# A change to a kernel

A Trainium2 kernel in raw Bass. Each change is traced through the code before it is run; then its result is given, and at the end why.

## The inputs

From the reference program:

~~~python
D_MODEL = 1024
BATCH = 1
SEQ = 256
DEPTH = 2
HEAD_DIM = 64
N_HEADS = D_MODEL // HEAD_DIM
D_MIX = N_HEADS * HEAD_DIM
H_A = N_HEADS // 2
H_B = N_HEADS - H_A
H_C = N_HEADS // 2
H_D = N_HEADS - H_C
D_FF = 256 * ((8 * D_MODEL + 3 * 256 - 1) // (3 * 256))
FFN_RES_WEIGHT = 0.5
Q_BLOCK = 128
MOBA_BLOCK = 256
MOBA_TOPK = 3
MOBA_Q_BLOCK = 64
DILATED_BRANCHES = ((128, 1), (512, 4), (2048, 16))
ROPE_THETA = 10000.0
RMS_EPS = 1e-6
N_EVEN = (DEPTH + 1) // 2
N_ODD = DEPTH // 2
DEPTH_2 = 1
NORM_EPS = 1e-6
PLE_DIM = 256
RW_HEADS = 8
RW_HEAD_DIM = 64
RW_WIDTH = RW_HEADS * RW_HEAD_DIM
RW_DECAY_LORA = 64
RW_ICLR_LORA = 64
RW_GATE_LORA = 128
RW_GN_EPS = 64e-5
RW_COLS = 3 * RW_WIDTH + 2 * RW_DECAY_LORA + 2 * RW_ICLR_LORA + RW_GATE_LORA
MLA_HEADS = 8
MLA_NOPE_DIM = 64
MLA_ROPE_DIM = 32
MLA_V_DIM = 64
MLA_QK_DIM = MLA_NOPE_DIM + MLA_ROPE_DIM
MLA_Q_RANK = 256
MLA_KV_RANK = 128
MLA_COLS = MLA_Q_RANK + MLA_KV_RANK + MLA_ROPE_DIM
N_BRANCHES = 2
def setup_inputs(seed=0):
    out = dict(first_inputs(seed))
    for name, value in second_inputs(seed + 1).items():
        if name != "x":
            out[name + "_2"] = value
    return out
def setup_inputs(seed=0):
    import zlib
    import numpy as np
    out = dict(_drawn_inputs(seed))
    spreads = {}
    factors = {'norm_ffn1': 2.891,
     'g_q_b': 7.936,
     'g_k_b': 8.0,
     'b_f': 3.716,
     'g_q_c': 6.557,
     'g_k_c': 6.888,
     'g_q_d': 8.0,
     'g_k_d': 8.0,
     'norm_ffn2': 3.442,
     'rw_w2_2': 64.0,
     'rw_a0_2': 3.967,
     'rw_k_k_2': 28.072,
     'rw_k_a_2': 8.646,
     'rw_gn_w_2': 26.584,
     'rw_gn_b_2': 64.0,
     'mla_g_qa_2': 8.0,
     'mla_g_kva_2': 5.497,
     'g_ple_2': 63.96,
     'rw_r_k_2': 5.367,
     'g_ffn_2': 8.0,
     'peer_u_2': 2.873}
    for name, (base, spread) in spreads.items():
        noise = np.random.default_rng([zlib.crc32(name.encode()), seed]).standard_normal(out[name].shape)
        drawn = base * np.exp(spread * noise) if base else spread * noise
        out[name] = __import__('jax').numpy.asarray(drawn.astype(out[name].dtype))
    for name, factor in factors.items():
        out[name] = (out[name] * factor).astype(out[name].dtype)
    return out
~~~

## The kernel

This version passes the check below. Parts that the changes do not touch are left out, as marked.

~~~python
from contextlib import ExitStack
import concourse.bass as bass
import numpy as np
from concourse import mybir
F32 = mybir.dt.float32
U32 = mybir.dt.uint32
F32R = mybir.dt.float32r
I32 = mybir.dt.int32
ACT = mybir.ActivationFunctionType
ALU = mybir.AluOpType
AX = mybir.AxisListType
P = 128
T = 256
D = 1024
KC = D // P
HD = 64
# ... lines 17 to 19 left out
EPS = 1e-6
N_KEYS = 128
NEG = -1.0e30
DECAY = float(np.exp(-0.5))
GN_EPS = 64e-5
# ... lines 25 to 32 left out
    VEC[_name] = _n
    _n += _w
NVEC = _n
CON = {}
_n = 0
# ... lines 38 to 44 stand in the diff
NCON = _n
NFIRST = CON["ident"]
def constants():
    c = np.zeros((P, NCON), np.float32)
    def put(name, value):
        value = np.asarray(value, np.float32)
        c[: value.shape[0], CON[name] : CON[name] + value.shape[1]] = value
    i = np.arange(P)
    row, col = i[:, None], i[None, :]
    put("ident", row == col)
    put("ones", np.ones((P, P)))
    put("heads", (row // HD) == (col // HD))
    put("suffix", -8.0 * (row >= col))
    put("after", -8.0 * np.ones((P, P)))
    tri = np.where(col <= row, 0.0, NEG)
    put("causal", np.concatenate([tri, np.zeros((P, P)), tri], 1))
    def branches(dist):
        n = ((dist >= 0) & (dist <= 128)).astype(int) + ((dist >= 0) & (dist % 4 == 0)) + ((dist >= 0) & (dist % 16 == 0))
        return np.where(n > 0, 8.0 * np.log(np.maximum(n, 1)), NEG)
    put("dilated", np.concatenate([branches(row - col), branches(128 + row - col), branches(row - col)], 1))
    inv = (1.0 / (np.float32(10000.0) ** (np.arange(0, HD, 2, dtype=np.float32) / np.float32(HD)))).astype(np.float32)
    ang = (np.arange(T, dtype=np.float32)[:, None] * inv[None, :]).astype(np.float32).astype(np.float64)
    put("cos", np.tile(np.cos(ang).T, (4, 1)))
    put("sin", np.tile(np.sin(ang).T, (4, 1)))
    turn = np.zeros((P, P))
    for h in (0, HD):
        for j in range(32):
            turn[h + 32 + j, h + j] = -1.0
            turn[h + j, h + 32 + j] = 1.0
    put("turn", turn)
    turn = np.zeros((P, 32))
    for j in range(16):
        turn[64 + 16 + j, j] = -1.0
# ... lines 78 to 90 stand in the diff
    put("inv", v)
    put("eps", np.tile(np.array([[EPS, GN_EPS, 1e-24, 0.0]]), (P, 1)))
    put("count", np.tile(np.arange(16)[None, :], (P, 1)))
    put("one", np.ones((P, 1)))
    return c
def pack_vectors(inputs):
    v = np.zeros((P, NVEC), np.float32)
    for name, at in VEC.items():
        a = np.asarray(inputs[name])
        if name.startswith("g_") and a.size == HD:
            v[:HD, at : at + 1] = a.reshape(HD, 1)
            v[HD:, at : at + 1] = a.reshape(HD, 1)
# ... lines 103 to 106 left out
def build(nc, A, out):
    ctx = ExitStack()
    with ctx:
        sb = lambda name, shape, dt=F32: ctx.enter_context(nc.sbuf_tensor(name + "_sb", shape, dt))
        sem = lambda name: ctx.enter_context(nc.semaphore(name))
# ... lines 112 to 118 left out
        con = sb("con", [P, NCON])
# ... lines 120 to 128 left out
        bank = [ctx.enter_context(nc.psum_tensor(f"bank{b}", [P, 512], F32)) for b in range(8)]
        def view(at, *shape, dt=None):
            n = int(np.prod(shape))
            assert at + n <= ARENA
            v = arena[:, at : at + n]
            if dt is not None:
                v = v.bitcast(dt)
            names = "abcde"[: len(shape)]
            if len(shape) == 1:
                return v
            return v.rearrange(f"p ({' '.join(names)}) -> p {' '.join(names)}", **{n_: s for n_, s in zip(names[1:], shape[1:])})
        C = lambda name, w, off=0: con[:, CON[name] + off : CON[name] + off + w]
        V = lambda name, c=0: vec[:, VEC[name] + c : VEC[name] + c + 1]
        ident = C("ident", P)
# ... lines 143 to 149 left out
        full = [sem(f"bank{b}_full") for b in range(8)]
# ... lines 151 to 153 left out
        def S(name):
            if name not in named:
                named[name] = sem(name)
            return named[name]
# ... lines 158 to 185 left out
        fill_of, fills = {}, [0] * 8
        def plan(label, b):
            fills[b] += 1
            assert label not in fill_of, label
            fill_of[label] = (b, fills[b])
        def fill_begin(pe, label):
            b, n = fill_of[label]
            if n > 1:
                pe.wait_ge(free[b], n - 1)
            return bank[b]
        def fill_end(ins, label):
            ins.then_inc(full[fill_of[label][0]], 1)
        def take(eng, label):
            b, n = fill_of[label]
            eng.wait_ge(full[b], n)
            return bank[b]
        def give(ins, label):
            ins.then_inc(free[fill_of[label][0]], 1)
        def filled(eng, label):
            b, n = fill_of[label]
            eng.wait_ge(full[b], n)
        def emptied(eng, label):
            b, n = fill_of[label]
            eng.wait_ge(free[b], n)
# ... lines 210 to 335 left out
        VM = view(19744, 2, 8, HD + 1)
# ... lines 337 to 346 left out
        AR = view(9984, 8, 2, 2, P)
# ... lines 348 to 352 left out
        KD = view(24320, 8, T)
        KK = view(26368, 4, T)
        G2 = [sgate, hT]
        VTM = view(27392, 2, 512)
        BTM = sq[:, 0:4, :].rearrange("p a b -> p (a b)").rearrange("p (d n) -> p d n", d=2)
# ... lines 358 to 366 stand in the diff
        UU = [view(26880 + 128 * u, P) for u in range(4)]
        ST = view(1024, 8, P)
        LORA = [view(8960, 512), view(9472, 512), view(27648, 512)]
        MG = view(9984, 8, T)
        MT = view(12032, 8, T)
        WAVES = [(0, 0), (1, 1), (0, 1), (1, 0)]
        HTOK = view(0, 2, D)
        SC = [view(2048, 16, P), view(4096, 16, P)]
        QP = view(6144, 4, T)
        ACC = [view(6144, D), view(2048, D)]
# ... lines 377 to 391 left out
        RINV = view(10624, 16)
        EIDX = view(10640, 2, P, dt=U32)
        DOTS = view(10896, 2, P)
        WT = view(11152, 2, P)
        PEX = view(11408, 2, P)
# ... lines 397 to 403 stand in the diff
        UNITS = [(tb, h) for tb in range(2) for h in range(8)]
        FIRST_HEADS = 6
        PIN = view(25216, 2, T)
        KEYS = view(25728, 16, P)
# ... lines 408 to 452 left out
        for w in range(4):
            for u in range(4):
                for e in range(2):
                    plan(("gram", w, u, e), 4 * e + u)
            for l in range(7):
                for u in range(4):
                    plan(("W", w, l, u), u)
# ... lines 460 to 467 stand in the diff
                plan(("O", w, u), u)
            if w < 2:
                for u in range(4):
                    plan(("ST", w, u), 4 + u)
        for j in range(2):
# ... lines 473 to 505 left out
        def _(sp):
# ... lines 507 to 511 left out
            def ffn(f):
                gate, up, down = ffn_w[f]
                def part(kind, g, i=0):
                    k = at["ffn", f] + place(kind, g)
                    n0 = i * 512 + g * 256
                    if kind == "down":
                        fetch(k, slot(k, 2, D), down[bass.ds(n0, 256), :].rearrange("(k p) n -> p k n", p=P), i)
# ... lines 519 to 545 left out
            cols = [(256 * s, 256 * s + 256) for s in range(9)] + [(2304, 2336)]
# ... lines 547 to 569 left out
        def _(pe):
            owed = [0]
            owed_pairs = [0]
            def mm(dst, lhsT, rhs, start, stop_, loose=False):
                return pe.matmul(dst, lhsT, rhs, start=start, stop=stop_, skip_group_check=loose)
# ... lines 575 to 595 left out
            def ffn(f, n):
                base, base_s = CHUNKS * f, SPLIT0["ffn", f]
                def gate_up(c, i):
# ... lines 599 to 601 left out
                    for j, kind in enumerate(("gate", "up")):
# ... lines 603 to 605 left out
                        lo = wlo(kind, g).rearrange("p (k n) -> p k n", k=KC)
                        cols = slice(s * P, (s + 1) * P)
# ... lines 608 to 617 left out
                def down(c, i):
# ... lines 619 to 623 left out
                    lo = wlo("down", g).rearrange("p (k n) -> p k n", k=2)[:, c % 2, :]
                    for m in range(KC):
                        cols = slice(m * P, (m + 1) * P)
# ... lines 627 to 736 left out
            def stick_scores(p):
# ... lines 738 to 740 left out
                for e in range(2):
                    q, k = head(QK, 0, 2 * p + e), head(QK, 8, 2 * p + e)
                    mm(b[e][:, T : T + P], k[:, P:T], q[:, P:T], False, False, loose=True).then_inc(S("z_ready"), 1)
# ... lines 744 to 776 left out
            def layer(l):
# ... lines 778 to 780 left out
                for s in range(QKV_SLOTS):
# ... lines 782 to 784 left out
                    for half, label in enumerate(chunks_of(l, s)):
                        b = fill_begin(pe, label)
                        cols = slice(half * P, (half + 1) * P)
# ... lines 788 to 908 left out
            def recurrence():
# ... lines 910 to 912 left out
                for d in range(2):
                    for hp in range(4):
                        for j, name in enumerate(("lw", "la")):
# ... lines 916 to 923 left out
                for j in range(2):
                    b = fill_begin(pe, ("kkss", j))
                    pe.wait_ge(S("kksq_ready"), 1)
                    fill_end(mm(b[:, 0:512], C("heads", P), sq[:, 2 * j : 2 * j + 2, :].rearrange("p a b -> p (a b)"), True, True),
                             ("kkss", j))
                for j in range(4):
                    c, half = j // 2, j % 2
                    b = fill_begin(pe, ("vtm", j))
                    for i in range(2):
                        ins = pe.transpose(b[:, i * P : (i + 1) * P], US[:, 8 + 2 * half + i, c * P : (c + 1) * P], ident)
# ... lines 934 to 936 left out
                for j in range(8):
                    d = j // 4
                    b = fill_begin(pe, ("bkt", j))
                    pe.transpose(b[:, 0:P], BT[:, j, d, :], ident)
                    fill_end(pe.transpose(b[:, P : 2 * P], KT[:, j, d, :], ident), ("bkt", j))
                pe.wait_ge(S("bonus_in_ready"), 4)
                for j in range(2):
                    b = fill_begin(pe, ("bonus", j))
                    fill_end(mm(b[:, 0:512], C("heads", P), US[:, 4 + 2 * j : 6 + 2 * j, :].rearrange("p a b -> p (a b)"), True, True),
# ... lines 946 to 951 left out
                for w, (d, c) in enumerate(WAVES):
                    for u in range(4):
                        j = 4 * d + u
                        for e in range(2):
                            ps = slice(64 * e, 64 * e + 64)
                            b = fill_begin(pe, ("gram", w, u, e))
# ... lines 958 to 1001 stand in the diff
                        b = fill_begin(pe, ("O", w, u))
                        emptied(pe, ("U", w, u))
                        if w >= 2:
                            mm(b[:, 0:P], ST[:, j, :], AR[:, j, c, 1, :], True, False, loose=True)
                        for e in range(2):
                            o = b[64 * e : 64 * e + 64, 0:P]
                            mm(o, VTM[:, c, u * P + e * HD : u * P + (e + 1) * HD], M4[u][:, e, 3, :], w < 2, False, loose=w >= 2)
                            ins = mm(o, UU[u][:, e * HD : (e + 1) * HD], M4[u][:, e, 1, :], False, True, loose=w >= 2)
                        fill_end(ins, ("O", w, u))
                    if w < 2:
                        for u in range(4):
                            b = fill_begin(pe, ("ST", w, u))
                            for e in range(2):
                                ps = slice(64 * e, 64 * e + 64)
                                cols = slice(u * P + e * HD, u * P + (e + 1) * HD)
                                mm(b[ps, 0:HD], BTM[:, d, cols], UU[u][:, e * HD : (e + 1) * HD], True, False)
                                ins = mm(b[ps, 0:HD], KTM[:, d, cols], VTM[:, c, cols], False, True)
                            fill_end(ins, ("ST", w, u))
                for name in ("gmean", "gvar"):
                    for j in range(2):
# ... lines 1022 to 1028 left out
                        fill_end(mm(b[:, 0:512], C("heads", P), src[:, 2 * j : 2 * j + 2, :].rearrange("p a b -> p (a b)"), True, True),
# ... lines 1030 to 1159 left out
        def _(act):
            chain = Chain(act_done)
            act.dma_start(xT[:, :, :], rows(A["xT"])).then_inc(loaded_x, 16)
            act.dma_start(con[:, 0:NFIRST], A["con"][:, 0:NFIRST]).then_inc(loaded_c, 16)
# ... lines 1164 to 1167 left out
            def high(f, kind, g, i=0):
# ... lines 1169 to 1173 left out
                act.activation(whi(kind, g), ring[:, k % RING, :], ACT.Copy).then_inc(hi_ready, 1)
            def high_qkv(l, s):
# ... lines 1176 to 1179 left out
                act.activation(qhi(s), ring[:, k % RING, :], ACT.Copy).then_inc(hi_ready, 1)
            def norm(n):
# ... lines 1182 to 1197 left out
                if n <= 5:
                    for k in range(KC):
                        act.wait_ge(S("xraw_ready"), KC * n + k + 1)
                        act.activation(xh[:, k, :], sq[:, k, :], ACT.Copy).then_inc(xh_ready, 1)
            def ffn(f):
# ... lines 1203 to 1207 left out
                if f == 0:
                    act.dma_start(con[:, NFIRST:NCON], A["con"][:, NFIRST:NCON]).then_inc(S("masks_loaded"), 16)
                    act.dma_start(WF, rows(A["w_in_cd"][0])[:, :, 3 * D : 3 * D + 8]).then_inc(S("wf_loaded"), 16)
                    act.dma_start(small[0:8, 40:41], A["b_f"].rearrange("a n -> n a")).then_inc(S("bf_loaded"), 16)
                act.preload_act_table(ACT.Silu)
                def chunk(c, i=0):
# ... lines 1214 to 1216 left out
                    act.activation(HH[:, c % 2, :], hT[:, c % 2, :], ACT.Copy).then_inc(hh_ready, 1)
# ... lines 1218 to 1254 left out
            def stick_keep(p):
                zl = [ZL[2 * (p % 2) + e] for e in range(2)]
                for e in range(2):
                    act.wait_ge(S("z_ready"), 2 * p + e + 1)
                    act.activation(zl[e], bank[fill_of["z", 0, p, e][0]][:, 0:384], ACT.Abs).then_inc(S("abs_ready"), 1)
# ... lines 1260 to 1262 left out
                for e in range(2):
                    act.wait_ge(S("zexp_ready"), 2 * p + e + 1)
                    act.activation(zl[e], zl[e], ACT.Ln, bias=C("one", 1)).then_inc(S("ln_ready"), 1)
# ... lines 1266 to 1269 left out
            def layer(l):
# ... lines 1271 to 1300 left out
                if l == 1:
# ... lines 1302 to 1305 left out
                    act.activation(FG[0:8, 0, :], FG[0:8, 0, :], ACT.Ln, bias=C("one", 1)[0:8, :]).then_inc(S("fln_ready"), 1)
# ... lines 1307 to 1334 left out
            def gates(first, last):
                for m in range(first, last):
                    b = take(act, ("gate", m))
                    give(act.activation(GATES[:, m, :], b[:, 0:T], ACT.Copy), ("gate", m))
            def latent():
# ... lines 1340 to 1349 left out
                for h in range(8):
                    b = take(act, ("mq", h))
                    give(act.activation(QM[0:96, h, :], b[0:96, 0:T], ACT.Copy), ("mq", h))
                for h in range(8):
                    b = take(act, ("mk", h))
                    give(act.activation(KM[0:64, h, :], b[0:64, 0:T], ACT.Copy), ("mk", h))
# ... lines 1356 to 1358 left out
            def recurrence():
# ... lines 1360 to 1371 left out
                for hp in range(4):
                    b = take(act, ("lg", hp))
                    give(act.activation(G2[hp // 2][:, hp % 2, :], b[:, 0:T], ACT.Copy), ("lg", hp))
# ... lines 1375 to 1382 left out
                for d, (q, q_in, s) in enumerate(((CF, CE, 1.0), (CE, CF, -1.0))):
                    js = slice(4 * d, 4 * d + 4)
                    act.activation(BT[:, js, :, :], q[:, js, :, :], ACT.Exp, scale=-s).then_inc(S("expd_ready"), 1)
                    act.activation(AR[:, js, :, 0, :], q_in[:, js, :, :], ACT.Exp, scale=s).then_inc(S("expd_ready"), 1)
                    act.activation(AR[:, js, :, 1, :], q[:, js, :, :], ACT.Exp, scale=s).then_inc(S("expd_ready"), 1)
                act.activation(SSC, SSC, ACT.Exp).then_inc(S("carry_ready"), 1)
                gates(8, 16)
# ... lines 1390 to 1403 stand in the diff
                for j in range(2):
                    emptied(act, ("gmean", j))
                act.activation(sq[:, 0:4, :], YR, ACT.Square).then_inc(S("ysq_ready"), 1)
                for j in range(2):
                    b = take(act, ("gvar", j))
                    give(act.activation(sq[:, 4 + 2 * j : 6 + 2 * j, :].rearrange("p a b -> p (a b)"), b[:, 0:512], ACT.Sqrt,
                                        bias=eps(1), scale=1.0 / HD), ("gvar", j))
                for m in range(8):
                    b = take(act, ("br", 1, m))
                    give(act.activation(MT[:, m, :], b[:, 0:T], ACT.Copy), ("br", 1, m))
                act.dma_start(PIN, rows(A["pT"])).then_inc(S("p_loaded"), 16)
                act.dma_start(KEYS, A["sub_keys_t"].rearrange("h d k -> d h k")).then_inc(S("keys_loaded"), 16)
            def experts():
                def head_out(h):
                    for m in (2 * h, 2 * h + 1):
                        b = take(act, ("pq", m))
                        give(act.activation(QP[:, m % 4, :], b[:, 0:T], ACT.Copy), ("pq", m))
                    b = take(act, ("sc", h))
                    sc = b[:, 0:512].rearrange("p (t c k) -> p t c k", t=2, c=2)
                    act.activation(SC[0][:, 2 * h : 2 * h + 2, :], sc[:, 0, :, :], ACT.Copy)
                    give(act.activation(SC[1][:, 2 * h : 2 * h + 2, :], sc[:, 1, :, :], ACT.Copy), ("sc", h))
                for h in range(FIRST_HEADS):
                    head_out(h)
                    if h == 0:
                        for j in range(4):
                            b = take(act, ("htok", j))
                            give(act.activation(HTOK[:, j // 2, (j % 2) * 512 : (j % 2 + 1) * 512], b[:, 0:512], ACT.Copy), ("htok", j))
                for u, (tb, h) in enumerate(UNITS):
                    es = slice(16 * h, 16 * h + 16)
# ... lines 1433 to 1440 left out
                    for e in range(16):
# ... lines 1442 to 1444 left out
                        act.activation(DG[n % ND], ident, ACT.Copy, scale=WT[:, tb, 16 * h + e : 16 * h + e + 1]).then_inc(S("diag_ready"), 1)
                    if u == 0:
                        for m in range(FIRST_HEADS, 8):
                            head_out(m)
                        for m in range(8):
                            b = take(act, ("pp", m))
                            give(act.activation(PLE[:, m, :], b[:, 0:T], ACT.Copy), ("pp", m))
                    if h == 7:
                        act.wait_ge(S("v_used"), 128 * (tb + 1))
                        for half in range(2):
                            act.activation(ACC[tb][:, 512 * half : 512 * half + 512], bank[2 * tb + half][:, :],
                                           ACT.Copy).then_inc(S("sums_out"), 1)
# ... lines 1457 to 1478 left out
        def _(dve):
# ... lines 1480 to 1512 left out
            def ffn(f):
# ... lines 1514 to 1533 left out
                for m in range(4):
                    dve.wait_ge(y_ready, 4 * f + m + 1)
                    xs = xT[:, 2 * m : 2 * m + 2, :].rearrange("p a b -> p (a b)")
                    dve.scalar_tensor_tensor(out=xs, in0=bank[m][:, :], scalar=0.5, in1=xs, op0=ALU.mult,
                                             op1=ALU.add).then_inc(x_ready, 1)
# ... lines 1539 to 1543 left out
            def soft_max(l, i):
                for e in range(2):
# ... lines 1546 to 1554 left out
                    mask = C("dilated" if l == 1 and i < 4 else "causal", 384)
# ... lines 1556 to 1583 left out
            def stick_sum(p):
                for e in range(2):
# ... lines 1586 to 1588 left out
                    dve.tensor_tensor(ZL[j], ZL[j], ZR[j], ALU.add).then_inc(S("softplus_ready"), 1)
# ... lines 1590 to 1592 left out
            def layer(l):
# ... lines 1594 to 1604 left out
                def turn(i):
# ... lines 1606 to 1616 left out
                    dve.tensor_tensor(qk, qk, rot, ALU.add).then_inc(S("rope_ready"), 1)
                for s in range(QKV_SLOTS):
                    if s < 4:
                        for _, _, j in chunks_of(l, s):
# ... lines 1621 to 1623 left out
                            if j == 0:
                                dve.memset(VT[:, :, :, HD:], 1.0).then_inc(S("ones_ready"), 1)
# ... lines 1626 to 1656 left out
            def second_in():
# ... lines 1658 to 1660 left out
                for g in range(3):
# ... lines 1662 to 1667 left out
                    for m in range(5 * g, 5 * g + 5):
                        dve.scalar_tensor_tensor(out=US[:, m, :], in0=US[:, m, :], scalar=V("rw_mu_2", m),
                                                 in1=U0[:, m, 1 : T + 1], op0=ALU.mult, op1=ALU.add).then_inc(S("shifted"), 1)
            def latent():
# ... lines 1672 to 1674 left out
                link(dve.tensor_scalar(POSF[r, :], POSF[r, :], C("inv", 1)[r, :], None, ALU.mult))
                whole, hi, lo = 12582912.0, 6.28125, 0.0019353071795864769
# ... lines 1677 to 1693 left out
                for j in range(2):
                    b = take(dve, ("mv", j))
                    give(dve.tensor_copy(VM[:, j, :, 0:HD], b[:, 0:512].rearrange("p (a c) -> p a c", a=8)), ("mv", j))
                    if j == 0:
                        dve.memset(VM[:, :, :, HD:], 1.0).then_inc(S("ones_ready"), 1)
# ... lines 1699 to 1708 left out
                dve.tensor_tensor(QM[r, :, :], QM[r, :, :], TMPM[r, :, :], ALU.add).then_inc(S("mrope_ready"), 1)
# ... lines 1710 to 1714 left out
                dve.tensor_tensor(KM[r, :, :], KR[r, :].unsqueeze(1).broadcast_to([32, 8, T]),
                                  POSF[r, :].unsqueeze(1).broadcast_to([32, 8, T]), ALU.add).then_inc(S("mrope_ready"), 1)
                soft(2, 4)
            def recurrence():
# ... lines 1719 to 1723 left out
                for j in range(8):
                    for c in range(2):
                        ins = dve.tensor_tensor_scan(CF[:, j, c, :], C("ones", P), CE[:, j, c, :], 0.0, ALU.mult, ALU.add)
# ... lines 1727 to 1730 left out
                for buf in (CF, CE):
                    ins = dve.tensor_tensor(buf, buf, REF.unsqueeze(3).broadcast_to([P, 8, 2, P]), ALU.subtract)
                link(ins)
                dve.tensor_tensor(SSC, CF[:, :, 0, P - 1], REF[:, :, 1], ALU.add).then_inc(S("decay_ready"), 1)
# ... lines 1735 to 1748 left out
                for d in range(2):
                    js = slice(4 * d, 4 * d + 4)
# ... lines 1751 to 1753 left out
                    dve.tensor_tensor(AR[:, js, :, 0, :], AR[:, js, :, 0, :], kk4, ALU.mult)
                    dve.tensor_tensor(AR[:, js, :, 1, :], AR[:, js, :, 1, :], r4, ALU.mult).then_inc(S("ar_ready"), 1)
# ... lines 1756 to 1759 left out
                for j in range(4):
                    b = take(dve, ("vtm", j))
                    give(dve.tensor_copy(VTM[:, j // 2, (j % 2) * T : (j % 2 + 1) * T], b[:, 0:T]), ("vtm", j))
# ... lines 1763 to 1767 left out
                for j in range(2):
                    b = take(dve, ("bonus", j))
                    give(dve.tensor_tensor(flat(US[:, 2 * j : 2 * j + 2, :]), b[:, 0:512], flat(US[:, 8 + 2 * j : 10 + 2 * j, :]),
                                           ALU.mult), ("bonus", j))
                for j in range(2):
# ... lines 1773 to 1779 stand in the diff
                        for e in range(2):
                            b = take(dve, ("gram", w, u, e))
                            give(dve.tensor_tensor(M4[u][:, e, :, :].rearrange("p (k a) t -> p k a t", k=2),
                                                   b[:, 0:512].rearrange("p (k a t) -> p k a t", k=2, a=2), seen, ALU.mult),
                                 ("gram", w, u, e))
# ... lines 1785 to 1801 stand in the diff
                        if w < 2:
                            ins = dve.tensor_copy(y, b[:, 0:P])
                        else:
                            ins = dve.tensor_tensor(y, y, b[:, 0:P], ALU.add)
                        give(ins, ("O", w, u))
                    if w < 2:
                        for u in range(4):
                            j = 4 * d + u
                            b = take(dve, ("ST", w, u))
                            for e in range(2):
                                ps = slice(64 * e, 64 * e + 64)
                                ins = dve.tensor_scalar(ST[ps, j, ps], b[ps, 0:HD], SSC[ps, j : j + 1], None, ALU.mult)
                            give(ins, ("ST", w, u))
                for j in range(2):
# ... lines 1816 to 1819 left out
                    give(dve.scalar_tensor_tensor(out=ys, in0=b[:, 0:512], scalar=-1.0 / HD, in1=ys, op0=ALU.mult, op1=ALU.add),
# ... lines 1821 to 1825 left out
                for hp in range(4):
                    ins = dve.tensor_scalar(YR[:, hp, :], YR[:, hp, :], V("rw_gn_w_2", hp), V("rw_gn_b_2", hp), ALU.mult, ALU.add)
                link(ins)
                link(dve.tensor_tensor(YR, YR, US[:, 0:4, :], ALU.add))
# ... lines 1830 to 1833 left out
            def branches_out():
# ... lines 1835 to 1838 left out
                for m in range(8):
# ... lines 1840 to 1842 left out
                    dve.tensor_tensor(MG[:, m, :], MG[:, m, :], MT[:, m, :], ALU.add).then_inc(S("merged"), 1)
                residual(("y", 2))
            def top16(scores, scratch, vals, idx):
                n = len(scores)
                for r in range(2):
                    src = scratch if r else scores
                    lo = slice(8 * r, 8 * r + 8)
                    for j in range(n):
                        ins = dve.max(vals[j][:, lo], src[j])
# ... lines 1852 to 1861 left out
            def best_sums(tb, heads):
# ... lines 1863 to 1876 left out
                count = C("count", 16).unsqueeze(1).broadcast_to([P, 16, 16])
# ... lines 1878 to 1956 left out
        def _(pool):
# ... lines 1958 to 1985 left out
            for j in range(8):
                emptied(pool, ("la", j // 4, j % 4))
                link(pool.tensor_scalar(KD[:, j, :], RATE[:, j, :], 1.0, V("rw_k_a_2", j % 4), ALU.subtract, ALU.mult))
                link(pool.tensor_scalar(KD[:, j, :], KD[:, j, :], 1.0, None, ALU.add))
                pool.tensor_tensor(KD[:, j, :], KD[:, j, :], US[:, 4 + j % 4, :], ALU.mult).then_inc(S("kd_ready"), 1)
            pool.wait_ge(S("kd_ready"), 8)
            pool.wait_ge(S("kk_ready"), 4)
            link(pool.tensor_tensor(US[:, 4:8, :], KD[:, 0:4, :], KD[:, 4:8, :], ALU.add))
            for hp in range(4):
# ... lines 1995 to 2012 stand in the diff
                if n >= len(row):
                    pool.wait_ge(S(used), n - len(row) + 1)
                pool.indirect_dma_start(out=row[n % len(row)], out_offset=None, in_=A[table][0],
                                        in_offset=bass.IndirectOffsetOnAxis(ap=EIDX[:, tb, 16 * h + e : 16 * h + e + 1], axis=0))\
                    .then_inc(S(f"{loaded}{n % len(row)}_loaded"), 16)
# ... lines 2018 to 2025 left out
def kernel(**inputs):
# ... lines 2027 to 2029 left out
    take = lambda name: np.ascontiguousarray(np.asarray(inputs[name]))
    arrays["xT"] = np.ascontiguousarray(take("x")[0].T)
    arrays["pT"] = np.ascontiguousarray(take("p_2")[0, 0].T)
    arrays["positions"] = take("positions_2")[0]
    keys = take("peer_sub_keys_2")[0].reshape(16, N_KEYS, P)
    arrays["sub_keys_t"] = np.ascontiguousarray(keys.transpose(0, 2, 1))
    arrays["con"] = constants()
# ... lines 2037 to 2047 left out
    out = nc.dram_tensor("out", (D, T), F32, kind="ExternalOutput").ap()
    build(nc, aps, out)
    r = run_bass_kernel_spmd(nc, [arrays], core_ids=[0])
    return np.ascontiguousarray(r.results[0]["out"].T)[None]
~~~

## The check

Each version is built for the chip and then run in the instruction-level simulator with its race detector on. The run must end, and the outputs must be finite and agree with the reference within bounds. A version can fail by a data race, a semaphore race, a deadlock, NaN or inf, wrong values, a read of memory that it has not written, or a refusal by the build. The simulator fills memory that was never written with NaN and refuses most reads of bytes that still belong to an earlier tile. The race detector takes semaphore waits and drains, with what follows from them, as order. Queue order serves between TensorE's matmuls and transposes, except in the row-tile case below; on another engine it does not order a compute instruction's write after an earlier compute instruction's read, whatever the distance. It also counts as data races, when nothing orders them, two engines on one PSUM bank and 32-partition quadrant, reads included; two matmuls from different row tiles of one tiling mode into one bank and quadrant; and two Pool instructions in which different Q7 cores both read or both write the same 16 partitions, the cores being counted from each operand's start partition. A wait on an engine's compute instruction covers its earlier compute instructions. Most reads of SBUF or PSUM bytes last written under another tensor's name are refused, padding included.

## Change 1, to the kernel above

~~~diff
--- before.py
+++ after.py
@@ -38,7 +38,7 @@
 for _name, _w in (
     ("ones", 128), ("eps", 4), ("ident", 128), ("heads", 128), ("suffix", 128), ("after", 128), ("causal", 384),
     ("dilated", 384), ("cos", 256), ("sin", 256), ("turn", 128), ("turn_mla", 32), ("seen", 512),
-    ("level", 2 * 7 * 128), ("inv", 1), ("count", 16), ("one", 1),
+    ("level", 2 * 6 * 64), ("eye", 64), ("inv", 1), ("count", 16), ("one", 1),
 ):
     CON[_name] = _n
     _n += _w
@@ -78,13 +78,15 @@
         turn[64 + j, 16 + j] = 1.0
     put("turn_mla", turn)
     put("seen", np.concatenate([row < col, row <= col, row > col, row >= col], 1))
-    level = np.zeros((P, 2, 7, P))
-    for l in range(7):
+    level = np.zeros((P, 2, 6, HD))
+    row64, col64 = row % HD, np.arange(HD)[None, :]
+    for l in range(6):
         n = 1 << l
-        same = (row // (2 * n)) == (col // (2 * n))
-        level[:, 0, l] = same & (row // n < col // n)
-        level[:, 1, l] = same & (row // n > col // n)
+        same = (row64 // (2 * n)) == (col64 // (2 * n))
+        level[:, 0, l] = same & (row64 // n < col64 // n)
+        level[:, 1, l] = same & (row64 // n > col64 // n)
     put("level", level.reshape(P, -1))
+    put("eye", row64 == col64)
     inv2 = (np.float32(10000.0) ** (-np.arange(0, 32, 2, dtype=np.float32) / np.float32(32))).astype(np.float32)
     v = np.zeros((P, 1))
     v[64:96, 0] = np.tile(inv2, 2)
@@ -358,9 +360,12 @@
         KTM = sq[:, 4:8, :].rearrange("p a b -> p (a b)").rearrange("p (d n) -> p d n", d=2)
         UNIT = 18176
         M4 = [view(UNIT + 2048 * u, 2, 4, P) for u in range(4)]
-        LV = [view(UNIT + 2048 * u + 1024, 2, P) for u in range(4)]
-        WW = [view(UNIT + 2048 * u + 1280, 2, P) for u in range(4)]
-        TNTT = [view(UNIT + 2048 * u + 1536, 2, 2, P) for u in range(4)]
+        LV = [[view(UNIT + 2048 * u + 1024 + P * j, 2, HD) for j in range(2)] for u in range(4)]
+        NC = [view(UNIT + 2048 * u + 1280, 2, HD) for u in range(4)]
+        WW = [view(UNIT + 2048 * u + 1408, 2, HD) for u in range(4)]
+        TNTT = [view(UNIT + 2048 * u + 1536, 2, 2, HD) for u in range(4)]
+        TO = [view(UNIT + 2048 * u + 1792, 2, HD) for u in range(4)]
+        HALF = [slice(0, HD), slice(HD, P)]
         SSC = small[:, 16:24]
         REF = small[:, 24:40].rearrange("p (a c) -> p a c", c=2)
         XX = [view(26368 + 128 * u, P) for u in range(4)]
@@ -397,7 +402,8 @@
         ND = 8
         DG = [view(11664 + P * j, P) for j in range(ND)]
         JUNK = [sq[:, 4 * j : 4 * j + 4, :].rearrange("p a b -> p (a b)") for j in range(2)]
-        spare = con[:, CON["causal"] : CON["causal"] + 3 * D]
+        spare = con[:, CON["heads"] : CON["heads"] + 3 * D]
+        assert CON["heads"] + 3 * D <= CON["inv"]
         UROW = [view(12688 + D * j, D) for j in range(7)]
         VROW = [view(12688 + D * j, D) for j in range(7, 12)] + [spare[:, D * j : D * (j + 1)] for j in range(3)]
         NU, NV = len(UROW), len(VROW)
@@ -460,8 +466,9 @@
                 if l:
                     for u in range(4):
                         plan(("TT", w, l, u), 4 + u)
-            for u in range(4):
-                plan(("X", w, u), u)
+                else:
+                    for u in range(4):
+                        plan(("X", w, u), u)
             for u in range(4):
                 plan(("U", w, u), 4 + u)
             for u in range(4):
@@ -958,44 +965,57 @@
                             ar = AR[ps, j, c, :, :].rearrange("p a b -> p (a b)")
                             mm(b[:, 0:T], BT[ps, j, c, :], ar, True, True)
                             fill_end(mm(b[:, T : 2 * T], KT[ps, j, c, :], ar, True, True), ("gram", w, u, e))
+                    early, late = HALF[d], HALF[1 - d]
                     for l in range(7):
                         for u in range(4):
                             b = fill_begin(pe, ("W", w, l, u))
-                            pe.wait_ge(S("level_ready"), 28 * w + 4 * l + u + 1)
+                            if l < 6:
+                                pe.wait_ge(S("level_ready"), 28 * w + (2 * u + 2 if l == 0 else 4 + 4 * l + u + 1))
                             if l:
                                 emptied(pe, ("TT", w, l - 1, u) if l > 1 else ("W", w, 0, u))
                             for e in range(2):
-                                if l:
-                                    ins = mm(b[:, e * P : (e + 1) * P], LV[u][:, e, :], TNTT[u][:, 0, e, :], True, True)
-                                else:
-                                    ins = pe.transpose(b[:, e * P : (e + 1) * P], LV[u][:, e, :], ident)
+                                cols = HALF[e]
+                                if l == 6:
+                                    ins = mm(b[late, cols], M4[u][early, e, 0, late], TNTT[u][early, 0, e, :], True, True)
+                                    continue
+                                for ps in HALF:
+                                    if l:
+                                        ins = mm(b[ps, cols], LV[u][l % 2][ps, e, :], TNTT[u][ps, 0, e, :], True, True)
+                                    else:
+                                        ins = mm(b[ps, cols], LV[u][0][ps, e, :], ident[ps, ps], True, True)
                             fill_end(ins, ("W", w, l, u))
-                        if l:
+                        if l == 0:
                             for u in range(4):
-                                b = fill_begin(pe, ("TT", w, l, u))
-                                emptied(pe, ("W", w, l, u))
+                                j = 4 * d + u
+                                b = fill_begin(pe, ("X", w, u))
+                                if w >= 2:
+                                    emptied(pe, ("ST", w - 2, u))
+                                    mm(b[:, 0:P], AR[:, j, c, 0, :], ST[:, j, :], True, False, loose=True)
                                 for e in range(2):
-                                    if l < 6:
-                                        mm(b[:, e * P : (e + 1) * P], TNTT[u][:, 1, e, :], WW[u][:, e, :], True, True)
-                                    ins = mm(b[:, (2 + e) * P : (3 + e) * P], WW[u][:, e, :], TNTT[u][:, 1, e, :], True, True)
-                                fill_end(ins, ("TT", w, l, u))
-                    for u in range(4):
-                        j = 4 * d + u
-                        b = fill_begin(pe, ("X", w, u))
-                        if w >= 2:
-                            emptied(pe, ("ST", w - 2, u))
-                        if w >= 2:
-                            mm(b[:, 0:P], AR[:, j, c, 0, :], ST[:, j, :], True, False, loose=True)
-                        for e in range(2):
-                            ins = mm(b[:, e * HD : (e + 1) * HD], M4[u][:, e, 2, :],
-                                     VTM[:, c, u * P + e * HD : u * P + (e + 1) * HD], w < 2, True, loose=w >= 2)
-                        fill_end(ins, ("X", w, u))
+                                    ins = mm(b[:, e * HD : (e + 1) * HD], M4[u][:, e, 2, :],
+                                             VTM[:, c, u * P + e * HD : u * P + (e + 1) * HD], w < 2, True, loose=w >= 2)
+                                fill_end(ins, ("X", w, u))
+                            continue
+                        for u in range(4):
+                            b = fill_begin(pe, ("TT", w, l, u))
+                            emptied(pe, ("W", w, l, u))
+                            for e in range(2):
+                                if l == 6:
+                                    ins = mm(b[early, HALF[e]], WW[u][late, e, :], TNTT[u][late, 1, e, :], True, True)
+                                    continue
+                                for ps in HALF:
+                                    mm(b[ps, HALF[e]], TNTT[u][ps, 1, e, :], WW[u][ps, e, :], True, True)
+                                for ps in HALF:
+                                    ins = mm(b[ps, P + e * HD : P + (e + 1) * HD], WW[u][ps, e, :], TNTT[u][ps, 1, e, :], True, True)
+                            fill_end(ins, ("TT", w, l, u))
                     for u in range(4):
                         b = fill_begin(pe, ("U", w, u))
                         emptied(pe, ("X", w, u))
                         emptied(pe, ("TT", w, 6, u))
                         for e in range(2):
-                            ins = mm(b[:, e * HD : (e + 1) * HD], TNTT[u][:, 1, e, :], XX[u][:, e * HD : (e + 1) * HD], True, True)
+                            cols = HALF[e]
+                            mm(b[early, cols], TNTT[u][early, 1, e, :], XX[u][early, cols], True, True)
+                            ins = mm(b[late, cols], TO[u][:, e, :], XX[u][:, cols], True, True)
                         fill_end(ins, ("U", w, u))
                     for u in range(4):
                         j = 4 * d + u
@@ -1390,14 +1410,20 @@
                 for m in (14, 15):
                     emptied(act, ("gate", m))
                 act.activation(GATES, GATES, ACT.Sigmoid).then_inc(S("gates_ready"), 1)
-                for w in range(4):
-                    for l in range(1, 7):
-                        for u in range(4):
-                            b = take(act, ("W", w, l, u))
-                            give(act.activation(WW[u].rearrange("p a b -> p (a b)"), b[:, 0:T], ACT.Copy), ("W", w, l, u))
+                for w, (d, c) in enumerate(WAVES):
+                    for u in range(4):
+                        emptied(act, ("gram", w, u, 0))
+                        emptied(act, ("gram", w, u, 1))
+                        for ps in HALF:
+                            act.activation(NC[u][ps, :, :], M4[u][ps, :, 0, ps], ACT.Copy).then_inc(S("blocks_ready"), 1)
                     for u in range(4):
                         b = take(act, ("X", w, u))
                         give(act.activation(XX[u], b[:, 0:P], ACT.Copy), ("X", w, u))
+                    for l in range(1, 7):
+                        ps = HALF[1 - d] if l == 6 else slice(0, P)
+                        for u in range(4):
+                            b = take(act, ("W", w, l, u))
+                            give(act.activation(WW[u][ps, :, :].rearrange("p a b -> p (a b)"), b[ps, 0:P], ACT.Copy), ("W", w, l, u))
                     for u in range(4):
                         b = take(act, ("U", w, u))
                         give(act.activation(UU[u], b[:, 0:P], ACT.Copy), ("U", w, u))
@@ -1773,7 +1799,7 @@
                     emptied(dve, ("bonus", j))
                 link(dve.memset(ST, 0.0))
                 dve.wait_ge(S("carry_ready"), 1)
-                eye = ident.unsqueeze(1).broadcast_to([P, 2, P])
+                eye = C("eye", HD).unsqueeze(1).broadcast_to([P, 2, HD])
                 for w, (d, c) in enumerate(WAVES):
                     seen = C("seen", 2 * P, 2 * P * d).rearrange("p (a b) -> p a b", a=2).unsqueeze(1).broadcast_to([P, 2, 2, P])
                     for u in range(4):
@@ -1785,17 +1811,24 @@
                     for l in range(7):
                         for u in range(4):
                             if l == 0:
-                                dve.wait_ge(S("level_ready"), 28 * w + u + 1)
-                                dve.tensor_tensor(TNTT[u][:, 1, :, :], LV[u], eye, ALU.add)
+                                dve.wait_ge(S("level_ready"), 28 * w + 2 * u + 2)
+                                dve.tensor_tensor(TNTT[u][:, 1, :, :], LV[u][0], eye, ALU.add)
                                 b = take(dve, ("W", w, 0, u))
-                                give(dve.tensor_tensor(TNTT[u][:, 0, :, :], b[:, 0:T].rearrange("p (a b) -> p a b", a=2), eye, ALU.add),
+                                give(dve.tensor_tensor(TNTT[u][:, 0, :, :], b[:, 0:P].rearrange("p (a b) -> p a b", a=2), eye, ALU.add),
                                      ("W", w, 0, u))
-                            else:
-                                b = take(dve, ("TT", w, l, u))
-                                half = TNTT[u].rearrange("p a e t -> p (a e t)")
-                                lo = 0 if l < 6 else 2 * P
-                                emptied(dve, ("TT", w, l - 1, u) if l > 1 else ("W", w, 0, u))
-                                give(dve.tensor_tensor(half[:, lo:512], half[:, lo:512], b[:, lo:512], ALU.add), ("TT", w, l, u))
+                                continue
+                            b = take(dve, ("TT", w, l, u))
+                            if l == 6:
+                                ps = HALF[d]
+                                give(dve.tensor_copy(TO[u][ps, :, :].rearrange("p e t -> p (e t)"), b[ps, 0:P]), ("TT", w, l, u))
+                                continue
+                            forms = TNTT[u].rearrange("p a e t -> p (a e t)")
+                            emptied(dve, ("TT", w, l - 1, u) if l > 1 else ("W", w, 0, u))
+                            if l == 5:
+                                ps = HALF[1 - d]
+                                dve.tensor_tensor(TO[u][ps, :, :].rearrange("p e t -> p (e t)"), TNTT[u][ps, 1, :, :].rearrange("p e t -> p (e t)"),
+                                                  b[ps, P:T], ALU.add)
+                            give(dve.tensor_tensor(forms, forms, b[:, 0:T], ALU.add), ("TT", w, l, u))
                     for u in range(4):
                         b = take(dve, ("O", w, u))
                         y = YR[:, u, c * P : (c + 1) * P]
@@ -1995,18 +2028,29 @@
                 link(pool.tensor_scalar(US[:, 4 + hp, :], US[:, 4 + hp, :], V("rw_r_k_2", hp), None, ALU.mult))
                 pool.tensor_tensor(US[:, 4 + hp, :], US[:, hp, :], US[:, 4 + hp, :], ALU.mult).then_inc(S("bonus_in_ready"), 1)
             for w, (d, c) in enumerate(WAVES):
-                for l in range(7):
+                for l in range(6):
+                    mask = C("level", HD, (6 * d + l) * HD).unsqueeze(1).broadcast_to([P, 2, HD])
+                    if l == 0:
+                        pool.wait_ge(S("bonus_in_ready"), 4)
+                        if w:
+                            pool.wait_ge(S("level_ready"), 28 * w)
+                    if l == 1:
+                        pool.wait_ge(S("level_ready"), 28 * w + 8)
                     for u in range(4):
                         if l == 0:
                             emptied(pool, ("gram", w, u, 0))
                             emptied(pool, ("gram", w, u, 1))
+                            for ps in HALF:
+                                pool.tensor_tensor(LV[u][0][ps, :, :], M4[u][ps, :, 0, ps], mask[ps, :, :], ALU.mult)\
+                                    .then_inc(S("level_ready"), 1)
+                            continue
+                        if l == 1:
+                            pool.wait_ge(S("blocks_ready"), 8 * w + 2 * u + 2)
                         else:
-                            b, n = fill_of["W", w, l - 1, u]
-                            pool.wait_ge(full[b], n)
-                            if l == 1:
+                            filled(pool, ("W", w, l - 2, u))
+                            if l == 2:
                                 emptied(pool, ("W", w, 0, u))
-                        mask = C("level", P, (7 * d + l) * P).unsqueeze(1).broadcast_to([P, 2, P])
-                        pool.tensor_tensor(LV[u], M4[u][:, :, 0, :], mask, ALU.mult).then_inc(S("level_ready"), 1)
+                        pool.tensor_tensor(LV[u][l % 2], NC[u], mask, ALU.mult).then_inc(S("level_ready"), 1)
             def rows_in(u, e, table, row, used, loaded):
                 tb, h = UNITS[u]
                 n = 16 * u + e
~~~

### Trace

1. The hunks, in order.
- `CON`: `level` shrinks from 1792 to 768 columns; `eye` (64) is new.
- `constants()`: six 64-wide level masks on `row % 64`; `eye` is two stacked 64×64 identities.
- Views: `LV[u]` becomes two buffers of [2, 64]; `NC`, `TO`, `HALF` are new; `WW`, `TNTT` become 64 wide.
- `spare` starts at `heads`, with an assert against `inv`.
- Plan: `X` moves behind `W` level 0, on bank u.
- PE: 64×64 matmuls per half, new `level_ready` counts, a special level 6, `X` early, `U` reads `TO`.
- ACT: copies into `NC` (`blocks_ready`), `X` before the `W` copies, half copy at level 6.
- DVE: new `eye`; an added write of `TO` at l = 5, a copy into `TO` at l = 6.
- Pool: six levels, split halves at l = 0, `LV[u][l % 2]` from `NC`.

2. Does the assert hold? From `heads` to `inv`: 128·3 + 384·2 + 256·2 + 128 + 32 + 512 + 768 + 64 = 3168, and 3·D = 3072. It holds. `spare` newly covers `heads`, `suffix`, `after`; `ident` ends at column 260, where `heads` begins, so the `DG` copies keep their identity. The waits at the head of `rows_in` are partly left out; no finding is drawn from them.

3. Layout within one unit of 2048 words: `M4` 0–1024, `LV` 1024–1280, `NC` 1280–1408, `WW` 1408–1536, `TNTT` 1536–1792, `TO` 1792–1920. The ranges are disjoint and all lie in `arena`. `NC[3]` starts at 18176 + 6144 + 1280 = 25600, inside `KD` (24320–26368). Pool's read of `KD` is linked ahead of `bonus_in_ready`, PE waits for 4 before the grams, and ACT writes `NC` only after `emptied(act, ("gram", w, u, 1))`. That chain puts the read first.

4. Operands. Pool's `M4[u][ps, :, 0, ps]` and `mask[ps, :, :]` share a start partition and lie in SBUF. The DVE add into `TO` has one SBUF input and one PSUM input. In every matmul both SBUF operands start on the same partition: `early` for W level 6, `late` for TT level 6. The U matmul `TO[u][:, e, :]` × `XX[u][:, cols]` is K = 128, M = 64, into 64 partitions. The shapes agree.

5. `level_ready`. Pool increments 2·4 = 8 at l = 0 and 4·5 = 20 after, 28 per wave. PE at w = 0: l = 0, u = 0 waits 2; l = 1, u = 0 waits 9, the first l = 1 increment; l = 5, u = 3 waits 28. At w = 3 the last wait is 84 + 28 = 112, the total. DVE waits 28w + 2u + 2, both halves of `LV[u][0]`. `blocks_ready` gets 8 per wave from ACT, and Pool waits 8w + 2u + 2. Each of the two semaphores has one producer.

6. Bank order. Bank u: gram e = 0, W0, X, W1…W6, O. Bank 4+u: gram e = 1, TT1…TT6, U, ST. PE issues in that order. X waits for DVE's give of W0, which needs only Pool's l = 0. W1 waits for ACT's give of X; ACT takes X right after the `NC` copies, and Pool's l = 1 needs only those copies. Pool's l = 2 needs W0 filled and emptied, l = 5 needs W3 filled. Every wait points at earlier work, so no cycle forms.

7. Do two row tiles meet in one bank and quadrant? In `mm(b[ps, cols], LV[u][l % 2][ps, e, :], ...)` rows 0–63 write partitions 0–63 and rows 64–127 write partitions 64–127: separate quadrants. W6 sends the `early` rows into the `late` partitions, which W5 wrote from the other row tile; `fill_begin` waits on `free[b]` between the two fills. TT6 after TT5 is guarded alike. In U the two matmuls write opposite halves. All new matmuls carry start and stop together, so no open sum loses its bits.

8. Q7 cores. At l = 0 the half 64–127 is counted to cores 0–3, while full instructions count it to cores 4–7. Before l = 0 stand `wait_ge(S("bonus_in_ready"), 4)` and, for w ≥ 1, `level_ready` ≥ 28w; before l = 1 stands 28w + 8. Both changes of mapping are fenced.

9. Reuse of the buffers. l = 2 rewrites `LV[u][0]` after `filled(pool, ("W", w, 0, u))` and `emptied(pool, ("W", w, 0, u))`; the latter covers DVE's earlier read for `TNTT[u][:, 1]`. l = 3 rewrites `LV[u][1]` after W1 is filled. `NC[u]` of wave w + 1 follows ACT's take of W5, whose fill waited for Pool's last read. `WW[u]` is rewritten after a fill that PE issued behind the TT matmuls reading it.

10. Written before read. DVE reads `b[:, 0:T]` for TT1–5: columns 0–127 and 128–255 are written on both halves. At l = 6 ACT reads `b[late, 0:P]` and DVE `b[early, 0:P]`, exactly what PE wrote. `TO[u]` gets its `late` half at l = 5 and its `early` half at l = 6; U waits `emptied(pe, ("TT", w, 6, u))`, which covers both DVE writes.

11. Neighbours of the added DVE instruction, at w = 0, d = 0, l = 5, u = 0, so `ps = HALF[1]`. First: `dve.tensor_tensor(TO[u][ps, ...], TNTT[u][ps, 1, :, :]..., b[ps, P:T], ALU.add)` reads words 128–255 of `TNTT[0]` on partitions 64–127. Next: `give(dve.tensor_tensor(forms, forms, b[:, 0:T], ALU.add), ...)` writes words 0–255 of `TNTT[0]` on all partitions. Does anything order that write behind the read? The first instruction has no `then_inc` and no `link`. The waits `take` and `emptied(dve, ("TT", w, 4, u))` both stand before it, and no line stands between the two. The Trainium skill, "VectorE: DVE Perf Modes", states that a Vector instruction waits for earlier ones to finish only when it is held, and that the per-op drain is not a visibility fence. The check grants queue order between TensorE's matmuls and transposes, except in the row-tile case, and on another engine refuses it for a compute instruction's write after an earlier compute instruction's read. The overlap of 128 words × 64 partitions is an unordered write after read, repeated 16 times over w and u.

12. Values, briefly. At l = 5 `TO[late]` should equal the updated transposed block, old `TNTT[late, 1]` plus `b[late, P:T]`. That holds only if the read sees the old bytes, which is the order missing in step 11. Level 6 forms the off-diagonal block from `M4[u][early, e, 0, late]` and the two diagonal inverses; nothing else in it points to a wrong result.

13. Weighing. The build should accept the operands, the counts match, and no cycle or unwritten read arises in levels 0 to 4. The pair in step 11 is unordered on every schedule and is met in the first wave at level 5, before any output is compared. The forecast is a data race on `TNTT[0]` between two consecutive DVE instructions.

Verdict before the run: it fails with a data race (chance of passing: 7 in 100).

### Result

The version failed with a data race.

~~~text
RaceCondition: Single-core race (core 0)
WRITE(arena_sb) without proper synchronization with prior op READ(arena_sb) which is DVE instruction #869, but this WRITE is only synchronized with DVE instructions through #868.
Prior Instruction I-13840 : DVE TensorTensor wait:S[bank4_free]>=44 out=[dt.float32@arena_sb_set+1838592:[[28416, 64], [1, 128]]] in=[dt.float32@arena_sb_set+1838464:[[28416, 64], [1, 128]], dt.float32@bank4_set+32896:[[512, 64], [1, 128]]] op=AluOpType.add 
Current Instruction I-13841 : DVE TensorTensor out=[dt.float32@arena_sb_set+19712:[[28416, 128], [1, 256]]] in=[dt.float32@arena_sb_set+19712:[[28416, 128], [1, 256]], dt.float32@bank4_set:[[512, 128], [1, 256]]] op=AluOpType.add  update:S[bank4_free]++1
~~~

## Trying a fix

Step 11 found this: I-13840 is DVE #869, the added `TO[0]` write; its read at 1838464 = 64·28416 + 19712 + 128 lies under I-13841's write at 19712, ordered only through #868. `link` on the reader supplies the missing wait and keeps the old bytes.

~~~diff
--- before.py
+++ after.py
@@ -1827,6 +1827,6 @@
                             if l == 5:
                                 ps = HALF[1 - d]
-                                dve.tensor_tensor(TO[u][ps, :, :].rearrange("p e t -> p (e t)"), TNTT[u][ps, 1, :, :].rearrange("p e t -> p (e t)"),
-                                                  b[ps, P:T], ALU.add)
+                                link(dve.tensor_tensor(TO[u][ps, :, :].rearrange("p e t -> p (e t)"), TNTT[u][ps, 1, :, :].rearrange("p e t -> p (e t)"),
+                                                       b[ps, P:T], ALU.add))
                             give(dve.tensor_tensor(forms, forms, b[:, 0:T], ALU.add), ("TT", w, l, u))
                     for u in range(4):
~~~

The body of `link` is not printed; its uses between dependent DVE instructions make it likely that it increments a chain semaphore and waits there. That orders all 16 pairs and adds no wait on another engine. Bank counts stay as they were. The remaining risk is a fault after wave 0, level 5, such as level 6, `TO` in U, or the moved `spare` with its left-out waits. These look sound where printed. Chance of passing: 84 in 100.

The patched version passed the check.

The run confirms that the ordered read closes the race, and that no later fault stops this version in the simulator; it was not run on a chip. `link` cures the fault. Its body is left out, so its wait was inferred from its uses. Untested alternative: copy the `late` half at l = 6, after `emptied(dve, ("TT", w, 5, u))`.

## Why change 1 failed

The rule that decides is the check's: off TensorE, queue order does not order a compute instruction's write after an earlier compute instruction's read; a semaphore wait or a drain must stand between them. Before the change these lines needed no further wait, for DVE issued one in-place update per unit and level from l = 1, behind `emptied(dve, ...)`.

Harm on a chip is unclear. The Trainium skill, "VectorE: DVE Perf Modes", gives a model in which a Vector instruction is held until all earlier ones finish when an operand starts in another quadrant than the last one from, or into, the same memory. In the reported pair the SBUF read starts at partition 64 and the update at partition 0, so the model holds the write; at d = 1 both start at partition 0 and it does not. Neither case was run on a chip.

The trace in hindsight. Step 11 decided it: the SBUF offset of the write gives u = 0 and the start of the read at partition 64 gives d = 0. It cites the rule on held instructions without applying it: by that rule the write it names, at d = 0, is held, and the pair is a race because the check counts only semaphore waits and drains as order. Step 2 is false in one remark: the head of `rows_in` is printed whole, between the diff and the listing, and what is left out is the lines after it. The trace named no second fault, and none showed. The patched version keeps the 64×64 matmuls, the `level_ready` counts, the `NC` copies and the full update at l = 5, so the doubts of steps 4 to 10 and the level-6 arithmetic of step 12 are settled for the simulator only.

To carry over. When an instruction is added on an engine other than TensorE, compare the partitions and words it reads with those that later instructions of that engine write, an in-place update included. An overlap of two compute instructions is unordered under this check, whatever the distance, unless a semaphore wait that covers the read, or a drain, stands between the two.
